# A change to a kernel

A Trainium2 kernel in raw Bass. Each change is traced through the code before it is run; then its result is given, and at the end why.

## The inputs

From the reference program:

~~~python
D_MODEL = 2048
BATCH = 1
SEQ = 512
DEPTH = 1
DEC_BATCH = 8
DEC_SEQ = 8
PAST_LEN = 2048
PAGE_SIZE = 128
D_CONV = D_MODEL // 2
CONV_GROUPS = 8
CONV_W = 31
HEAD_DIM = 128
N_HEADS = (D_MODEL // 2) // HEAD_DIM
N_KV_HEADS = 2
D_ATTN = N_HEADS * HEAD_DIM
D_MIX = D_CONV + D_ATTN
KV_W = N_KV_HEADS * HEAD_DIM
N_IDX_HEADS = 16
IDX_DIM = 64
TOPK_MAX = 256
Q_BLOCK = 128
ROPE_THETA = 10000.0
D_FF = 5632
FFN_CONV_W = 3
EPS = 1e-6
IN_SIZES = [D_CONV, D_CONV, D_ATTN, KV_W, KV_W, N_IDX_HEADS * IDX_DIM, IDX_DIM, N_IDX_HEADS]
IN_SPLITS = [sum(IN_SIZES[:i + 1]) for i in range(len(IN_SIZES) - 1)]
N_IN = sum(IN_SIZES)
kernel_name = 'hymba_conformer_dsa_convffn_step'
_drawn_inputs = setup_inputs
def setup_inputs(seed: int = 0) -> dict:
    key = jax.random.key(seed)
    ks = jax.random.split(key, 32)
    f32 = jnp.float32
    nrm = lambda k, shp, s: jax.random.normal(k, shp, f32) * s
    n_pages = PAST_LEN // PAGE_SIZE
    n_used = DEC_BATCH * n_pages
    n_pool = n_used + max(1, n_used // 4)
    page_table = jax.random.permutation(ks[0], n_pool)[:n_used].reshape(DEC_BATCH, n_pages).astype(jnp.int32)
    D = D_MODEL
    return {
        'x_prompt': nrm(ks[1], (BATCH, SEQ, D), 1.0),
        'x_sample': nrm(ks[2], (DEC_BATCH, DEC_SEQ, D), 1.0),
        'cache_k': nrm(ks[3], (DEPTH, n_pool, PAGE_SIZE, N_KV_HEADS, HEAD_DIM), 1.0),
        'cache_v': nrm(ks[4], (DEPTH, n_pool, PAGE_SIZE, N_KV_HEADS, HEAD_DIM), 1.0),
        'cache_kidx': nrm(ks[5], (DEPTH, n_pool, PAGE_SIZE, IDX_DIM), 1.0),
        'state_conv': nrm(ks[6], (DEPTH, DEC_BATCH, CONV_W - 1, D_CONV), 0.5),
        'state_ffn': nrm(ks[7], (DEPTH, DEC_BATCH, FFN_CONV_W - 1, 2 * D_FF), 1.0),
        'page_table': page_table,
        'c_prompt': nrm(ks[8], (BATCH, D), 1.0),
        'c_sample': nrm(ks[9], (DEC_BATCH, D), 1.0),
        'norm1': 1.0 + nrm(ks[10], (DEPTH, D), 0.02),
        'w_ada': nrm(ks[11], (DEPTH, D, 6 * D), 0.5 * D ** -0.5),
        'b_ada': nrm(ks[12], (DEPTH, 6 * D), 0.02),
        'w_in': nrm(ks[13], (DEPTH, D, N_IN), D ** -0.5),
        'g_q': 1.0 + nrm(ks[14], (DEPTH, HEAD_DIM), 0.02),
        'g_k': 1.0 + nrm(ks[15], (DEPTH, HEAD_DIM), 0.02),
        'w_dw_a': nrm(ks[16], (DEPTH, CONV_W, D_CONV), CONV_W ** -0.5),
        'b_dw_a': nrm(ks[17], (DEPTH, D_CONV), 0.02),
        'gn_g': 1.0 + nrm(ks[18], (DEPTH, D_CONV), 0.02),
        'gn_b': nrm(ks[19], (DEPTH, D_CONV), 0.02),
        'g_o': 1.0 + nrm(ks[20], (DEPTH, HEAD_DIM), 0.02),
        'w_out': nrm(ks[21], (DEPTH, D_MIX, D), D_MIX ** -0.5),
        'norm2': 1.0 + nrm(ks[22], (DEPTH, D), 0.02),
        'w_up': nrm(ks[23], (DEPTH, D, 2 * D_FF), D ** -0.5),
        'w_dw_f': nrm(ks[24], (DEPTH, FFN_CONV_W, 2 * D_FF), FFN_CONV_W ** -0.5),
        'b_dw_f': nrm(ks[25], (DEPTH, 2 * D_FF), 0.02),
        'w_down': nrm(ks[26], (DEPTH, D_FF, D), D_FF ** -0.5),
    }
def setup_inputs(seed=0):
    import zlib
    import numpy as np
    out = dict(_drawn_inputs(seed))
    spreads = {}
    factors = {'g_q': 8.0,
     'g_k': 2.809,
     'b_dw_a': 8.0,
     'gn_g': 38.73,
     'gn_b': 37.044,
     'g_o': 27.162,
     'norm2': 7.809,
     'b_dw_f': 8.0}
    for name, (base, spread) in spreads.items():
        noise = np.random.default_rng([zlib.crc32(name.encode()), seed]).standard_normal(out[name].shape)
        drawn = base * np.exp(spread * noise) if base else spread * noise
        out[name] = __import__('jax').numpy.asarray(drawn.astype(out[name].dtype))
    for name, factor in factors.items():
        out[name] = (out[name] * factor).astype(out[name].dtype)
    return out
~~~

## The kernel

This version passes the check below. Parts that the changes do not touch are left out, as marked.

~~~python
import numpy as np
import concourse.bass as bass
from concourse import mybir
from contextlib import ExitStack
F32 = mybir.dt.float32
F32R = mybir.dt.float32r
BF16 = mybir.dt.bfloat16
I32 = mybir.dt.int32
ACT = mybir.ActivationFunctionType
ALU = mybir.AluOpType
AX = mybir.AxisListType
D, SEQ, DB, DS = 2048, 512, 8, 8
NS = DB * DS
T = SEQ + NS
TH = T // 2
KT = D // 128
PAGES, PG = 16, 128
PAST = PAGES * PG
POOL = 160
HD, NH, NKV = 128, 8, 2
NIH, IDXD = 16, 64
DFF = 5632
FT = DFF // 128
CW = 31
NC = 9
# ... lines 26 to 28 left out
NEW = PAST + DS
PADK = PAST + NS
K_PROMPT, K_DEC = 128, 256
# ... lines 32 to 38 stand in the diff
U_QKV = U_MIX + 8 * 12
U_ADB = U_QKV + 12 * 2
U_OUT = U_ADB + 8 * 8
U_FFN = U_OUT + 16 * 2
ADA1, ADA2, ADA3 = 64, 64, 64
def const_table():
    cols, parts, at = {}, [], 0
# ... lines 46 to 52 left out
    def rot(d, n):
        r = np.zeros((n, n), np.float32)
        for m in range(n):
            lo = m % d < d // 2
# ... lines 57 to 70 left out
    scale = IDXD ** -0.5 * NIH ** -0.5
# ... lines 72 to 97 left out
class Tally:
    def __init__(self, base, i=0, per=0):
        self.base, self.i, self.per = base, i, per
        self.whole = ADA1 if base < U_QKV else ADA1 + ADA2 if base < U_ADB else ADA1 + ADA2 + ADA3
        self.whole_per = 8 if U_MIX <= base < U_QKV else 0
    def slot(self, k, n):
        assert self.per % n == 0
        return (self.base + k) % n
    def turn(self, k, n):
        return (self.base + k) // n + self.i * (self.per // n)
    def index(self, k):
        return self.base - self.whole + k + self.i * (self.per - self.whole_per)
class Chain:
    def __init__(self, eng, sem):
        self.eng, self.sem, self.n, self.sym, self.held = eng, sem, 0, 0, 0
# ... lines 113 to 118 left out
    def hold(self, ins):
        self.raise_(ins)
        self.held = self.n
    def catch(self):
        self.eng.wait_ge(self.sem, self.held + self.sym)
    def enter(self, i, start, per):
        self.start_n, self.per = self.n, per
        self.sym = (i - start) * per
    def leave(self, turns):
        assert self.n - self.start_n == self.per, ("raises a turn", self.n - self.start_n, self.per)
        self.n = self.start_n + turns * self.per
        self.sym = 0
def layer_program(nc, x_prompt, x_sample, cache_k, cache_v, cache_kidx, state_conv, state_ffn, page_table,
# ... lines 132 to 134 left out
    V, A, G = nc.vector, nc.scalar, nc.gpsimd
    mm, tr = nc.tensor.matmul, nc.tensor.transpose
    ctx = ExitStack()
    with ctx:
        def sb(name, shape, dt=F32):
            return ctx.enter_context(nc.sbuf_tensor(name, shape, dt))
        def at(offset, name, shape, dt=F32):
            with ExitStack() as inner:
                if offset:
                    inner.enter_context(nc.sbuf_tensor(f"below_{name}", [128, offset // 4], F32))
                return inner.enter_context(nc.sbuf_tensor(name, shape, dt))
        def sem(name):
            return ctx.enter_context(nc.semaphore(name))
        ident_t = sb("ident", [128, 128])
        ident = ident_t[:, :]
# ... lines 150 to 154 left out
        vT = sb("vT", [128, 8, 128])
# ... lines 156 to 163 left out
        tmp = sb("tmp", [128, 2, T])
        sq = sb("sq", [128, 2, T])
# ... lines 166 to 172 stand in the diff
        b8 = sb("b8", [NS, 8])
        small = sb("small", [128, 8, 8])
        ptab = sb("ptab", [1, DB * PAGES], I32)
        Osb = tmp[:, :, :].rearrange("p a b -> p (a b)")[:, 0:1024]
        TB = T * 4
        XB = KT * TB
        XH = at(0, "XH", [128, KT, T], F32R)
        XL = at(XB, "XL", [128, KT, T], F32R)
        o_c = 2 * XB
        n_small = cols["small"][1]
        cst = at(o_c, "cst", [128, n_small])
        o_tab = o_c + -(-n_small * 4 // 32) * 32
# ... lines 185 to 188 left out
        o_w = -(-(o_sc + 6144 + NEW * 4) // 32) * 32
# ... lines 190 to 193 left out
        xT = at(o_w, "xT", [128, KT, T])
# ... lines 195 to 222 left out
        PTd = at(o_tab + PADK * 4, "PTd", [128, PAGES + 1, NS])
        Pm = at(65536, "Pm", [128, 2, 512])
# ... lines 225 to 239 stand in the diff
        def pair(n, rows=128):
            return ps_all[0:rows, n:n + 2, 0:TH]
# ... lines 242 to 245 left out
        def cc(name, rows=128):
# ... lines 247 to 250 left out
        B_DWA, GN_G, GN_B, G_Q, G_K, G_O = 32, 40, 48, 56, 57, 58
# ... lines 252 to 257 left out
        s_hi, s_lo, s_used, s_au = sem("s_hi"), sem("s_lo"), sem("s_used"), sem("s_au")
# ... lines 259 to 263 left out
        s_sq, s_ssq, s_sqr = sem("s_sq"), sem("s_ssq"), sem("s_sqr")
        s_adr, s_adt, s_ade = sem("s_adr"), sem("s_adt"), sem("s_ade")
        s_ht, s_hh, s_X = sem("s_ht"), sem("s_hh"), sem("s_X")
# ... lines 267 to 287 left out
        s_dq, s_dy = sem("s_dq"), sem("s_dy")
        s_dos, s_dosq = sem("s_dos"), sem("s_dosq")
        s_x2 = [sem(f"s_xb{n}") for n in range(2)]
        s_x2t, s_x2e = sem("s_x2t"), sem("s_x2e")
# ... lines 292 to 302 stand in the diff
        def rows(ap, tiles):
            return ap.rearrange("(k p) n -> p k n", k=tiles)
# ... lines 305 to 322 left out
        def _(sp):
            def taken(n):
                sp.wait_ge(s_lo, n + 1)
            def multiplied(n):
                sp.wait_ge(s_au, n + 1)
            def weight(u, k, src, width):
                sp.dma_start(raw[:, u.slot(k, 4), :].rearrange("p (k n) -> p k n", n=width), src)\
                    .then_inc(s_raw[u.slot(k, 4)], 16)
            def chunk(u, k, mat, col, width=128, before=None):
                for h in range(2):
                    if before:
                        before(h)
                    else:
                        taken(u.index(k + h) - 4)
                    s = u.slot(k + h, 4)
                    sp.dma_start(raw[:, s, 0:8 * width].rearrange("p (k n) -> p k n", n=width),
                                 rows(mat[h * 1024:h * 1024 + 1024, bass.ds(col, width)], 8)).then_inc(s_raw[s], 16)
# ... lines 340 to 416 left out
            sp.wait_ge(s_doe, DB)
            for n in range(5):
                w(sp, s_x2t, 4 * (n - 1))
                src = x_prompt[0, n * 128:n * 128 + 128, :] if n < 4 else x_sample.rearrange("b t d -> (b t) d")
                sp.dma_start(xN2[0:128 if n < 4 else NS, n % 2, :], src).then_inc(s_x2[n % 2], 16)
            for c in range(2):
                chunk(Tally(U_OUT), 2 * c, wout, 128 * c, before=lambda h: multiplied(ADA1 + ADA2 + ADA3 - 4 + 2 * c + h))
# ... lines 424 to 486 stand in the diff
            G.memset(csT[:, :, NC:], 0.0).then_inc(s_ready, 1)
            def lo(u, k, n, width=1024):
                for m in range(k, k + n):
                    pool.wait_ge(s_hi, u.index(m) + 1)
                    G.tensor_tensor(wlo[:, u.slot(m, 2), 0:width], raw[:, u.slot(m, 4), 0:width],
                                    whi[:, u.slot(m, 2), 0:width].bitcast(F32), ALU.subtract).then_inc(s_lo, 1)
# ... lines 493 to 499 left out
            with pool.Fori(0, 8) as i:
                lo(Tally(U_MIX, i, 12), 0, 4)
                pool.wait_ge(s_ae, i + 1)
                pool.dma_start(nconv_s[0, :, 22:30, bass.ds(i * 128, 128)], cvs[:, 0, :]).then_inc(s_ao, 16)
                pool.dma_start(nconv_p[0, 0, :, bass.ds(i * 128, 128)], cvs[0:30, 1, :]).then_inc(s_ao, 16)
            with pool.Fori(0, 6) as i:
                lo(Tally(U_QKV, i, 4), 0, 4)
            pool.wait_ge(s_used, Tally(U_OUT).index(0) + 2)
            for b in range(DB):
                w(pool, s_dv, b - 1)
# ... lines 510 to 519 stand in the diff
            a = cols["ident"][0]
            act.dma_start(ident, consts[:, a:a + 128]).then_inc(s_cst, 16)
# ... lines 522 to 535 left out
            for n in range(5):
                src = x_prompt[0, n * 128:n * 128 + 128, :] if n < 4 else x_sample.rearrange("b t d -> (b t) d")
# ... lines 538 to 545 left out
            def hi(u, k, n=1, width=1024):
                for m in range(k, k + n):
                    act.wait_ge(s_raw[u.slot(m, 4)], (u.turn(m, 4) + 1) * 16)
                    act.wait_ge(s_used, u.index(m) + 1)
                    A.activation(whi[:, u.slot(m, 2), 0:width], raw[:, u.slot(m, 4), 0:width], ACT.Copy)\
                        .then_inc(s_hi, 1)
# ... lines 552 to 655 left out
            for u in range(34):
# ... lines 657 to 664 left out
                S = (u // 8 + 1) * 128
# ... lines 666 to 681 left out
            act.wait_ge(s_doe, DB)
            for k in range(KT):
                src = convT[:, k, :] if k < 8 else qT[:, k - 8, :]
                A.activation(XH[:, k, :], src, ACT.Copy).then_inc(s_mh, 1)
            hi(Tally(U_OUT), 0, 4)
# ... lines 687 to 755 stand in the diff
            def unit(u, m, dst, k0, first, last, width=128, kts=8, nn=0, stride=None, opH=None, opL=None, inc=True,
                     operand_from=None):
                stride = stride or width
                s = u.slot(m, 2)
                for k in range(kts):
                    if operand_from is not None:
                        pe.wait_ge(s_X, operand_from + k0 + k + 1)
# ... lines 763 to 774 left out
            def gemm(u, k, slot, rows_=128, operand_from=None):
                for m in range(2):
                    pe.wait_ge(s_lo, u.index(k + m) + 1)
                    unit(u, k + m, pair(2 * slot, rows_), m * 8, m == 0, m == 1, width=rows_, opH=XHt, opL=XLt,
                         operand_from=operand_from)
# ... lines 780 to 1076 left out
            def d_logits(b):
                pe.wait_ge(s_kte, 8 * b + 8)
                for ch in range(5):
                    S = 512 if ch < 4 else NS
# ... lines 1081 to 1140 left out
            def sum_x1(k, slot):
                pe.wait_ge(s_sq, k + (KT + 1))
                for t in range(2):
                    ins = mm(bank(6 + t, 128, 0, TH), ones[:, :], sq[:, slot, t * TH:t * TH + TH],
                             start=isinstance(k, int) and k == 0, stop=isinstance(k, int) and k == KT - 1)
                ins.then_inc(s_ssq, 1)
# ... lines 1147 to 1219 stand in the diff
            dve.wait_ge(s_cst, 48)
            V.tensor_copy(identB[:, :], ident)
# ... lines 1222 to 1226 left out
            for n, r in enumerate([59, 96, 88, 128, 120, 88, 88, 88]):
                if n % 4 == 0:
                    dve.wait_ge(s_vTt, n // 4 + 1)
                last = V.tensor_copy(vT[:, n, 0:r], bank(7 if n < 4 else 6, 128, n % 4 * 128, n % 4 * 128 + r))
                if n % 4 == 3:
                    last.then_inc(s_vTe, 1)
# ... lines 1233 to 1243 stand in the diff
            def modulation(norm, sc):
                link(STT(modA[:, :, :], adaT[:, sc:sc + KT, :], 1.0, norm().unsqueeze(2).to_broadcast([128, KT, NC]),
                         ALU.add, ALU.mult))
            def operand(n0, sh, scaled):
                at0 = n0 * 2 * KT
                for k in range(KT + 1):
                    if scaled and k % 4 == 0 and k < KT:
# ... lines 1251 to 1257 stand in the diff
                        TS(t[:, 0:SEQ], src[:, 0:SEQ], modA[:, k, 0:1], adaT[:, sh + k, 0:1], ALU.mult, ALU.add)
                        link(TT(by8(t[:, SEQ:T]), by8(src[:, SEQ:T]), modA[:, k, 1:].unsqueeze(2).to_broadcast([128, DB, DS]),
# ... lines 1260 to 1269 left out
            for k in range(KT):
                last = TT(xT[:, k, :], xT[:, k, :], rstd[:, :], ALU.mult)
# ... lines 1272 to 1321 left out
            for n in range(48):
                j, h = n // 16, n % 16
                S = (j + 2) * 128
# ... lines 1325 to 1487 left out
            for s in range(32 + 4):
# ... lines 1489 to 1492 left out
                if 0 <= s - 1 < 32:
                    u = s - 1
                    S = (u // 8 + 1) * 128
# ... lines 1496 to 1550 left out
            for k in range(KT):
                src = convT[:, k, :] if k < 8 else qT[:, k - 8, :]
                dve.wait_ge(s_mh, k + 1)
# ... lines 1554 to 1566 stand in the diff
                link.catch()
                TT(row[:, SEQ:T], row[:, SEQ:T], yS[:, :], ALU.add).then_inc(s_out, 1)
                dve.wait_ge(s_out, done)
            with dve.Fori(0, 8) as i:
                link.enter(i, 0, 2)
                for c in range(2):
                    dve.wait_ge(s_used, Tally(U_OUT, i, 4).index(2 * c + 1) + 3)
                    residual(2 * i + c, c, 32, 2 * i + (c + 1), s_x1)
                link.leave(8)
            dve.wait_ge(s_x1, 16)
            modulation(n2, 64)
# ... lines 1578 to 1658 stand in the diff
_OUTS = [(1, SEQ, D), (DB, DS, D), (1, 1, SEQ, NKV, HD), (1, 1, SEQ, NKV, HD), (1, 1, SEQ, IDXD), (1, 1, CW - 1, D // 2),
         (1, 1, 2, 2 * DFF), (1, DB, DS, NKV, HD), (1, DB, DS, NKV, HD), (1, DB, DS, IDXD), (1, DB, CW - 1, D // 2),
# ... lines 1661 to 1676 left out
~~~

## The check

Each version is built for the chip and then run in the instruction-level simulator with its race detector on. The run must end, and the outputs must be finite and agree with the reference within bounds. A version can fail by a data race, a semaphore race, a deadlock, NaN or inf, wrong values, a read of memory that it has not written, or a refusal by the build. The simulator fills memory that was never written with NaN and refuses most reads of bytes that still belong to an earlier tile. The race detector takes semaphore waits and drains, with what follows from them, as order. Queue order serves between TensorE's matmuls and transposes, except in the row-tile case below; on another engine it does not order a compute instruction's write after an earlier compute instruction's read, whatever the distance. It also counts as data races, when nothing orders them, two engines on one PSUM bank and 32-partition quadrant, reads included; two matmuls from different row tiles of one tiling mode into one bank and quadrant; and two Pool instructions in which different Q7 cores both read or both write the same 16 partitions, the cores being counted from each operand's start partition. A wait on an engine's compute instruction covers its earlier compute instructions. Most reads of SBUF or PSUM bytes last written under another tensor's name are refused, padding included.

## Change 1, to the kernel above

~~~diff
--- before.py
+++ after.py
@@ -32,7 +32,8 @@
 OUTSIDE, TAKEN, TAKEN_LIM, BLOCKED = -1e38, -3e38, -2e38, -1e30
 SCORE_BANKS = (4, 6, 7)
 KID = 8
-NG, GT = 22, 2
+NG, GT = 11, 4
+SN_T = 11
 U_ADA = 0
 U_IDX = U_ADA + 8 * 8
 U_MIX = U_IDX + 9 * 2
@@ -166,7 +167,6 @@
         stage = sb("stage", [128, 512])
         rotG = sb("rotG", [128, 2, 128])
         yS = sb("yS", [128, NS])
-        uS = sb("uS", [128, 2, 2 * DB])
         kS = sb("kS", [NS, 128])
         dum = sb("dum", [128, 1])
         mx8 = sb("mx8", [128, 4, 8])
@@ -225,15 +225,21 @@
         PTs = at(65536 + 4096, "PTs", [128, 2, 512])
         qD = at(o_tab + PADK * 4 + 8192, "qD", [128, DB, NH, DS])
         xN2 = at(o_tab, "xN2", [128, 2, D])
-        gH = at(o_c, "gH", [128, 2, GT, T], F32R)
-        gL = at(o_c + 2 * GT * TB, "gL", [128, 2, GT, T], F32R)
-        o_f = o_w + KT * TB
+        o_x = o_w + 576
+        x1T = at(o_x, "x1T", [128, KT, T])
+        gH = at(o_c, "gH", [128, GT + 1, T], F32R)
+        gL = at(o_c + (GT + 1) * TB, "gL", [128, GT + 1, T], F32R)
+        o_f = o_x + KT * TB
         up = at(o_f, "up", [128, 2, 2 + SEQ])
         us = at(o_f + 4128, "us", [128, 2, DB, 2 + DS])
-        o_g = o_c + 4 * GT * TB
-        sN = at(o_g, "sN", [16, 2, GT * 128])
-        sF = at(o_g + 2048, "sF", [128, 2 * GT, 16])
-        fo = at(o_f + 4800, "fo", [16, 2, 2, GT * 128])
+        sF = at(o_f + 4800, "sF", [128, FT * 2, 2 * DB])
+        uS = at(o_f + 10432, "uS", [128, 2, 2 * GT, 2 * DB])
+        uP = at(o_f + 11456, "uP", [128, 2, 2 * GT, 2])
+        foS = at(o_f + 11584, "foS", [128, 2, 128])
+        foP = at(o_f + 12608, "foP", [4 * GT, 2, 128])
+        sN = at(o_tab, "sN", [128, SN_T * 128])
+        yst = [tmp[:, 0, 0:512], tmp[:, 1, 0:512], sq[:, 0, 0:512], sq[:, 1, 0:512]]
+        yss = stage[0:NS, :].rearrange("p (a c) -> p a c", c=128)
         ps_all = ctx.enter_context(nc.psum_tensor("ps", [128, 8, 512], F32))
         def bank(n, rows=128, c0=0, c1=512):
             return ps_all[0:rows, n, c0:c1]
@@ -292,11 +298,17 @@
         s_mh = sem("s_mh")
         s_x1 = sem("s_x1")
         s_sn, s_snt, s_sne = sem("s_sn"), sem("s_snt"), sem("s_sne")
-        s_g1, s_gl, s_gt, s_g, s_gh = sem("s_g1"), sem("s_gl"), sem("s_gt"), sem("s_g"), sem("s_gh")
-        s_uv, s_fot, s_foe, s_foo = sem("s_uv"), sem("s_fot"), sem("s_foe"), sem("s_foo")
-        s_yt, s_ye, s_yo = sem("s_yt"), sem("s_ye"), [sem("s_yo0"), sem("s_yo1")]
+        s_gl, s_gt, s_g, s_gh = sem("s_gl"), sem("s_gt"), sem("s_g"), sem("s_gh")
+        s_uv, s_t0, s_c3 = sem("s_uv"), sem("s_t0"), sem("s_c3")
+        s_up0 = sem("s_up0")
+        s_fot, s_foe, s_foo = sem("s_fot"), sem("s_foe"), [sem("s_foo0"), sem("s_foo1")]
+        s_yt, s_ye, s_yo = sem("s_yt"), sem("s_ye"), [sem(f"s_yo{n}") for n in range(4)]
         s_end = sem("s_end")
         block = ctx.enter_context(nc.Block())
+        def slot_of(par, j):
+            return j if j else GT * par
+        def by8(ap):
+            return ap.rearrange("p (b t) -> p b t", t=DS)
         def w(eng, s, v):
             if not isinstance(v, int) or v > 0:
                 eng.wait_ge(s, v)
@@ -424,63 +436,59 @@
             with sp.Fori(1, 8) as i:
                 for c in range(2):
                     chunk(Tally(U_OUT, i, 4), 2 * c, wout, i * 256 + 128 * c)
-            def up_units(u, k, g, q):
-                j, v = q // 2, q % 2
-                chunk(u, k, wup, g * (GT * 128) + (v * DFF + j * 128))
-            def state_load(g):
-                w(sp, s_snt, g)
+            def up_units(u, k, g, j, rows_of=None):
                 for v in range(2):
-                    sp.dma_start(sN[:, v, :], state_ffn[0].rearrange("b r c -> (b r) c")
-                                 [:, bass.ds(g * (GT * 128) + v * DFF, GT * 128)]).then_inc(s_sn, 16)
+                    def before(h):
+                        taken(u.index(k + 2 * v + h) - 4)
+                        if rows_of is not None and h + v == 0:
+                            rows_ready(rows_of)
+                    chunk(u, k + 2 * v, wup, g * (GT * 128) + (v * DFF + j * 128), before=before)
+            def down_unit(u, k, g, m):
+                taken(u.index(k) - 4)
+                weight(u, k, rows(wdn[bass.ds(g * (GT * 128), GT * 128), m * 256:m * 256 + 256], GT), 256)
             def rows_ready(g):
-                sp.wait_ge(s_foe, 2 * g + 2)
-            def down_unit(u, k, g, m, rows_of=None):
-                taken(u.index(k) - 4)
-                if rows_of is not None:
-                    rows_ready(rows_of)
-                weight(u, k, rows(wdn[bass.ds(g * (GT * 128), GT * 128), m * 512:m * 512 + 512], GT), 512)
-            def ffn_out(g):
+                sp.wait_ge(s_foe, g + 1)
+            def ffn_out(g, par):
                 for v in range(2):
                     cs = bass.ds(g * (GT * 128) + v * DFF, GT * 128)
-                    sp.dma_start(nffn_p[0, 0, :, cs], fo[0:2, 0, v, :]).then_inc(s_foo, 16)
-                    sp.dma_start(nffn_s[0].rearrange("b r c -> (b r) c")[:, cs], fo[:, 1, v, :]).then_inc(s_foo, 16)
-            for q in range(2):
-                up_units(Tally(U_FFN), 2 * q, 0, q)
-            sp.wait_ge(s_x1, KT)
-            state_load(0)
-            for q in range(2, 4):
-                up_units(Tally(U_FFN), 2 * q, 0, q)
-            def group(u, g):
-                state_load(g)
-                for q in range(4):
-                    up_units(u, 3 * q, g, q)
-                    down_unit(u, 3 * q + 2, g - 1, q, rows_of=g - 1 if q == 1 else None)
-                    if q == 1:
-                        ffn_out(g - 1)
-            with sp.Fori(0, 10) as r:
-                group(Tally(U_FFN + 8, r, 24), 2 * r + 1)
-                group(Tally(U_FFN + 20, r, 24), 2 * r + 2)
-            group(Tally(U_FFN + 8 + 240), 21)
-            for m in range(4):
-                down_unit(Tally(U_FFN + 8 + 252), m, 21, m)
-            rows_ready(21)
-            ffn_out(21)
-            for n in range(20):
-                tt, q = n // 4, n % 4
+                    sp.dma_start(nffn_s[0].rearrange("b r c -> (b r) c")[:, cs].rearrange("r (j c) -> j r c", c=128),
+                                 foS[64 * v:64 * v + 64, par, :]).then_inc(s_foo[par], 16)
+                    sp.dma_start(nffn_p[0, 0, :, cs].rearrange("r (j c) -> j r c", c=128),
+                                 foP[8 * v:8 * v + 8, par, :]).then_inc(s_foo[par], 16)
+            for h in range(8):
+                sp.dma_start(sN[16 * h:16 * h + 16, :], state_ffn[0].rearrange("b r c -> (b r) c")
+                             [:, h * SN_T * 128:(h + 1) * SN_T * 128]).then_inc(s_sn, 16)
+            for j in range(GT):
+                up_units(Tally(U_FFN), 4 * j, 0, j)
+            def group(u, g, par):
+                up_units(u, 0, g + 1, 0)
+                for m in range(8):
+                    down_unit(u, 4 + m, g, m)
+                up_units(u, 12, g + 1, 1)
+                up_units(u, 16, g + 1, 2, rows_of=g)
+                ffn_out(g, par)
+                up_units(u, 20, g + 1, 3)
+            with sp.Fori(0, 5) as r:
+                group(Tally(U_FFN + 16, r, 48), 2 * r, 0)
+                group(Tally(U_FFN + 40, r, 48), 2 * r + 1, 1)
+            for m in range(8):
+                down_unit(Tally(U_FFN + 256), m, 10, m)
+            rows_ready(10)
+            ffn_out(10, 0)
+            for n in range(KT):
                 sp.wait_ge(s_ye, n + 1)
-                if tt < 4:
-                    sp.dma_start(y_p[0, tt * 128:tt * 128 + 128, q * 512:q * 512 + 512], tmp[:, n % 2, 0:512])\
-                        .then_inc(s_yo[n % 2], 16)
-                else:
-                    sp.dma_start(y_s.rearrange("b t d -> (b t) d")[:, q * 512:q * 512 + 512], tmp[0:NS, n % 2, 0:512])\
-                        .then_inc(s_yo[n % 2], 16)
+                cs = slice(n * 128, n * 128 + 128)
+                sp.dma_start(y_p[0, :, cs].rearrange("(t p) c -> p t c", p=128),
+                             yst[n % 4].rearrange("p (t c) -> p t c", c=128)).then_inc(s_yo[n % 4], 16)
+                sp.dma_start(y_s.rearrange("b t d -> (b t) d")[:, cs], yss[:, n % 4, :]).then_inc(s_yo[n % 4], 16)
             sp.wait_ge(s_end, 16)
             sp.wait_ge(s_kio, 32)
             sp.wait_ge(s_ao, 8 * 32)
             sp.wait_ge(s_vo, 4 * 32)
-            sp.wait_ge(s_foo, NG * 64)
-            for n in range(2):
-                sp.wait_ge(s_yo[n], 160)
+            sp.wait_ge(s_foo[0], 6 * 64)
+            sp.wait_ge(s_foo[1], 5 * 64)
+            for n in range(4):
+                sp.wait_ge(s_yo[n], 4 * 32)
         @block.gpsimd
         def _(pool):
             G.memset(ones[:, :], 1.0).then_inc(s_ready, 1)
@@ -510,10 +518,10 @@
                 pages_of(pool, lambda k: Vp[:, b % 2, k, :], cache_v, b, 0, PAGES, s_vp[b % 2])
             with pool.Fori(0, 8) as i:
                 lo(Tally(U_OUT, i, 4), 0, 4)
-            lo(Tally(U_FFN), 0, 8)
-            with pool.Fori(0, 21) as i:
-                lo(Tally(U_FFN + 8, i, 12), 0, 12)
-            lo(Tally(U_FFN + 8 + 252), 0, 4)
+            with pool.Fori(0, 2) as i:
+                lo(Tally(U_FFN, i, 8), 0, 8)
+            with pool.Fori(0, 31) as i:
+                lo(Tally(U_FFN + 16, i, 8), 0, 8)
         @block.scalar
         def _(act):
             act.dma_start(cst[:, :], consts[:, 0:n_small]).then_inc(s_cst, 16)
@@ -687,69 +695,121 @@
             def square_x1(k, slot):
                 act.wait_ge(s_x1, k + 1)
                 act.wait_ge(s_ssq, k + (KT - 1))
-                A.activation(sq[:, slot, :], xT[:, bass.ds(k, 1), :].rearrange("p a t -> p (a t)"), ACT.Square).then_inc(s_sq, 1)
+                A.activation(sq[:, slot, :], x1T[:, bass.ds(k, 1), :].rearrange("p a t -> p (a t)"), ACT.Square).then_inc(s_sq, 1)
             with act.Fori(1, 8) as i:
                 for c in range(2):
                     hi(Tally(U_OUT, i, 4), 2 * c, 2)
                     square_x1(2 * i + (c - 2), c)
+            for half in range(2):
+                act.wait_ge(s_snt, half + 1)
+                if half == 0:
+                    A.activation(sF[:, :, :].rearrange("p (h i) r -> p i h r", i=SN_T)[:, 0:8],
+                                 ps_all[:, 4:6, :].rearrange("p a (i h r) -> p (a i) h r", h=8, r=16), ACT.Copy).then_inc(s_sne, 1)
+                else:
+                    A.activation(sF[:, :, :].rearrange("p (h i) r -> p i h r", i=SN_T)[:, 8:11],
+                                 bank(4, 128, 0, 384).rearrange("p (i h r) -> p i h r", h=8, r=16), ACT.Copy).then_inc(s_sne, 1)
             square_x1(KT - 2, 0)
             square_x1(KT - 1, 1)
             act.wait_ge(s_ssq, 2 * KT)
             A.activation(halves(rstd[:, :]), pair(6), ACT.Sqrt, bias=eps[:, 0:1], scale=1.0 / D).then_inc(s_sqr, 1)
             hi(Tally(U_FFN), 0, 2)
             operand_hi(1)
-            def fo_rows(g, j):
-                act.wait_ge(s_fot, 2 * g + j + 1)
-                if j == 0:
-                    w(act, s_foo, 64 * g)
-                for v in range(2):
-                    A.activation(fo[0:2, 0, v, j * 128:j * 128 + 128], bank(5, 2, v * 256, v * 256 + 128), ACT.Copy)
-                    last = A.activation(fo[0:16, 1, v, j * 128:j * 128 + 128], bank(5, 16, v * 256 + 128, v * 256 + 256),
-                                        ACT.Copy)
-                last.then_inc(s_foe, 1)
+            def up_evac(u, k, g, j, v):
+                e = 8 * g + 2 * j + v
+                ch = g * GT + (j + v * FT)
+                act.wait_ge(s_used, u.index(k) + 3)
+                w(act, s_c3, e - 1)
+                s_ = by8(bank(2 * v + 1, 128, SEQ - TH, TH))
+                A.activation(up[:, v, 2:2 + TH], bank(2 * v, 128, 0, TH), ACT.Copy)
+                A.activation(up[:, v, 2 + TH:], bank(2 * v + 1, 128, 0, SEQ - TH), ACT.Copy)
+                A.activation(us[:, v, :, 2:], s_, ACT.Copy)
+                A.activation(us[:, v, :, 0:2], sF[:, bass.ds(ch, 1), :].rearrange("p a (b r) -> p (a b) r", r=2), ACT.Copy)\
+                    .then_inc(s_uv, 1)
+                act.wait_ge(s_uv, e + 1)
+                if v == 1:
+                    w(act, s_gt, 4 * g + j)
+                bias, tap = vT[:, 2, bass.ds(ch, 1)], vT[:, 5, bass.ds(ch, 1)]
+                A.activation(tmp[:, v, 0:SEQ], up[:, v, 0:SEQ], ACT.Identity, bias=bias, scale=tap)
+                A.activation(by8(tmp[:, v, SEQ:T]), us[:, v, :, 0:DS], ACT.Identity, bias=bias, scale=tap).then_inc(s_t0, 1)
             def silu_gate(g, j):
-                act.wait_ge(s_g1, 2 * g + j + 1)
+                e = 8 * g + 2 * j
+                act.wait_ge(s_c3, e + 1)
+                w(act, s_gh, 4 * g + j)
                 A.activation(sq[:, 0, :], tmp[:, 0, :], ACT.Silu).then_inc(s_gl, 1)
-            def g_hi(g, j, par):
-                act.wait_ge(s_gt, 2 * g + j + 1)
-                A.activation(gH[:, par, j, :], sq[:, 1, :], ACT.Copy).then_inc(s_gh, 1)
-            def group_end(g, par):
-                fo_rows(g, 1)
-                g_hi(g, 1, par)
-            def group(u, g, par, down=True):
-                n = 3 if down else 2
-                if down:
-                    hi(u, 0, 2)
-                    group_end(g - 1, 1 - par)
-                    hi(u, 2, 1)
-                hi(u, n, 2)
-                silu_gate(g, 0)
-                if down:
-                    hi(u, 5, 1)
-                hi(u, 2 * n, 2)
-                fo_rows(g, 0)
-                g_hi(g, 0, par)
-                if down:
-                    hi(u, 8, 1)
-                hi(u, 3 * n, 2)
-                silu_gate(g, 1)
-                if down:
-                    hi(u, 11, 1)
-            group(Tally(U_FFN), 0, 0, down=False)
-            with act.Fori(0, 10) as r:
-                group(Tally(U_FFN + 8, r, 24), 2 * r + 1, 1)
-                group(Tally(U_FFN + 20, r, 24), 2 * r + 2, 0)
-            group(Tally(U_FFN + 8 + 240), 21, 1)
-            hi(Tally(U_FFN + 8 + 252), 0, 2)
-            group_end(21, 1)
-            hi(Tally(U_FFN + 8 + 252), 2, 2)
-            for n in range(20):
-                if n % 2:
-                    act.wait_ge(s_yt, n + 1)
-                    w(act, s_yo[1], 16 * (n // 2))
-                    act.wait_ge(s_ye, n)
-                    r_ = 128 if n < 16 else NS
-                    A.activation(tmp[0:r_, 1, 0:512], bank(4 + n % 4, r_), ACT.Copy).then_inc(s_ye, 1)
+            def g_hi(g, j, slot):
+                act.wait_ge(s_gt, 4 * g + j + 1)
+                A.activation(gH[:, slot, :], sq[:, 1, :], ACT.Copy).then_inc(s_gh, 1)
+            def fo_rows(g, par):
+                act.wait_ge(s_fot, g + 1)
+                w(act, s_foo[par], (g - par) * 32)
+                A.activation(foS[:, par, :], bank(5, 128, 0, 128), ACT.Copy)
+                A.activation(foP[:, par, :], bank(5, 16, 128, 256), ACT.Copy).then_inc(s_foe, 1)
+            def up_pair(u, k, g, j, first=False):
+                hi(u, k + 1)
+                hi(u, k + 2)
+                hi(u, k + 3)
+                up_evac(u, k + 1, g, j, 0)
+                hi(u, k + 4)
+                silu_gate(g, j)
+            act.wait_ge(s_up0, 1)
+            u = Tally(U_FFN)
+            for j in range(GT):
+                if j:
+                    hi(u, 4 * j + 1)
+                    up_evac(u, 4 * j - 1, 0, j - 1, 1)
+                    hi(u, 4 * j + 2)
+                    g_hi(0, j - 1, slot_of(0, j - 1))
+                else:
+                    hi(u, 2)
+                hi(u, 4 * j + 3)
+                up_evac(u, 4 * j + 1, 0, j, 0)
+                hi(u, 4 * j + 4)
+                silu_gate(0, j)
+            def group(u, g, par):
+                before = Tally(u.base - 24, u.i, u.per) if u.base > U_FFN + 16 else None
+                for j in range(GT):
+                    k = 8 + 4 * j if j else 0
+                    at_ = k - 1 if j != 1 else 3
+                    hi(u, k + 1)
+                    if j != 1:
+                        up_evac(u, k - 1, g if j == 0 else g + 1, GT - 1 if j == 0 else j - 1, 1)
+                    hi(u, k + 2)
+                    if j != 1:
+                        g_hi(g if j == 0 else g + 1, GT - 1 if j == 0 else j - 1, slot_of(par if j == 0 else 1 - par, GT - 1 if j == 0 else j - 1))
+                    hi(u, k + 3)
+                    up_evac(u, k + 1, g + 1, j, 0)
+                    hi(u, k + 4)
+                    silu_gate(g + 1, j)
+                    if j == 0:
+                        hi(u, 5)
+                        up_evac(u, 3, g + 1, 0, 1)
+                        hi(u, 6)
+                        g_hi(g + 1, 0, slot_of(1 - par, 0))
+                        for m in range(7, 10):
+                            hi(u, m)
+                        fo_rows(g, par)
+                        for m in range(10, 13):
+                            hi(u, m)
+            with act.Fori(0, 5) as r:
+                group(Tally(U_FFN + 16, r, 48), 2 * r, 0)
+                group(Tally(U_FFN + 40, r, 48), 2 * r + 1, 1)
+            u = Tally(U_FFN + 256)
+            hi(u, 1)
+            up_evac(u, -1, 10, 3, 1)
+            g_hi(10, 3, 3)
+            fo_rows(10, 0)
+            def y_rows(n):
+                act.wait_ge(s_yt, n + 1)
+                w(act, s_yo[n % 4], 32 * (n // 4))
+                A.activation(yst[n % 4], bank(n % 2), ACT.Copy)
+                A.activation(yss[:, n % 4, :], bank(4 + n % 2, NS, 0, 128), ACT.Copy).then_inc(s_ye, 1)
+            for m in range(2, 8):
+                hi(u, m)
+                if m >= 4:
+                    y_rows(2 * m - 8)
+                    y_rows(2 * m - 7)
+            for n in range(8, KT):
+                y_rows(n)
         @block.tensor
         def _(pe):
             pe.sem_inc(s_used, 2)
@@ -1147,73 +1207,77 @@
             out_turn(1)
             with pe.Fori(2, 8) as i:
                 out_turn(i)
+            pe.wait_ge(s_sn, 128)
+            for i in range(SN_T):
+                if i == 8:
+                    pe.wait_ge(s_sne, 1)
+                ins = tr(bank(4 + i % 8 // 4, 128, i % 4 * 128, i % 4 * 128 + 128), sN[:, i * 128:i * 128 + 128], ident)
+                if i in (7, SN_T - 1):
+                    ins.then_inc(s_snt, 1)
             sum_x1(KT - 2, 0)
             sum_x1(KT - 1, 1)
-            def state_rows(g, j):
-                pe.wait_ge(s_uv, 4 * g + 2 * j + 2)
-                w(pe, s_foe, 2 * g + j)
-                for v in range(2):
-                    tr(bank(5, 2, v * 256, v * 256 + 128), up[:, v, SEQ:], ident)
-                    ins = tr(bank(5, 16, v * 256 + 128, v * 256 + 256), uS[:, v, :], ident)
-                ins.then_inc(s_fot, 1)
-            def down(u, k, g, par, m, tail=False):
-                gh = lambda kk, t: gH[:, par, kk, t * TH:t * TH + TH]
-                gl = lambda kk, t: gL[:, par, kk, t * TH:t * TH + TH]
+            def state_rows(g, par):
+                pe.wait_ge(s_c3, 8 * g + 8)
+                w(pe, s_foe, g)
+                tr(bank(5, 128, 0, 128), uS[:, par, :, :].rearrange("p q r -> p (q r)"), ident)
+                tr(bank(5, 4 * GT, 128, 256), uP[:, par, :, :].rearrange("p q r -> p (q r)"), ident).then_inc(s_fot, 1)
+            def up_gemm(u, k, g, j, v, operand_from=None):
+                e = 8 * g + 2 * j + v
+                w(pe, s_uv, e - 1)
+                gemm(u, k, v, operand_from=operand_from)
+            def down(u, k, g, par, m):
+                gh = lambda kk, t: gH[:, slot_of(par, kk), t * TH:t * TH + TH]
+                gl = lambda kk, t: gL[:, slot_of(par, kk), t * TH:t * TH + TH]
                 pe.wait_ge(s_lo, u.index(k) + 1)
-                for nn in range(4):
-                    n = 4 * m + nn
-                    if nn == 0 and not tail:
-                        pe.wait_ge(s_uv, 4 * (g + 1) + m)
-                    else:
-                        pe.wait_ge(s_dy, 16 * g + (n + 1))
-                    ins = unit(u, k, pair(6 if nn % 2 else 2 * (1 - m % 2)), 0, True, True, width=128, kts=GT, nn=nn,
-                               stride=512, opH=gh, opL=gl, inc=(nn == 3))
-                    if nn < 3:
+                for nn in range(2):
+                    n = 2 * m + nn
+                    pe.wait_ge(s_dy, 16 * g + n + 1)
+                    if n == 1 and not isinstance(g, int):
+                        pe.wait_ge(s_uv, 8 * g + 10)
+                    ins = unit(u, k, pair(2 if nn else 6), 0, True, True, width=128, kts=GT, nn=nn,
+                               stride=256, opH=gh, opL=gl, inc=(nn == 1))
+                    if nn == 0:
                         ins.then_inc(s_dq, 1)
-            def group(u, g, par, with_down=True):
-                pe.wait_ge(s_sn, 32 * (g + 1))
-                w(pe, s_sne, g)
-                for j in range(GT):
-                    for v in range(2):
-                        ins = mm(bank(4, 128, (2 * j + v) * 16, (2 * j + v) * 16 + 16), sN[:, v, j * 128:j * 128 + 128],
-                                 ident[0:16, 0:16], start=True, stop=True)
-                ins.then_inc(s_snt, 1)
-                for q in range(4):
-                    if with_down:
-                        pe.wait_ge(s_dy, 16 * g + (4 * q - 15))
-                        if q == 0:
-                            pe.wait_ge(s_uv, 4 * g - 1)
-                        gemm(u, 3 * q, q % 2)
-                        if q == 0:
-                            pe.wait_ge(s_g, 2 * g)
-                        down(u, 3 * q + 2, g - 1, 1 - par, q)
-                    else:
-                        w(pe, s_uv, q - 1)
-                        gemm(u, 2 * q, q % 2, operand_from=2 * KT if q == 0 else None)
-                    if q % 2:
-                        state_rows(g, q // 2)
-            group(Tally(U_FFN), 0, 0, False)
-            with pe.Fori(0, 10) as r:
-                group(Tally(U_FFN + 8, r, 24), 2 * r + 1, 1)
-                group(Tally(U_FFN + 20, r, 24), 2 * r + 2, 0)
-            group(Tally(U_FFN + 248), 21, 1)
+            def group(u, g, par):
+                up_gemm(u, 0, g + 1, 0, 0)
+                up_gemm(u, 2, g + 1, 0, 1)
+                pe.wait_ge(s_g, 4 * g + 4)
+                for m in range(8):
+                    down(u, 4 + m, g, par, m)
+                    if m == 3:
+                        state_rows(g, par)
+                for j in range(1, GT):
+                    if j == 1:
+                        pe.wait_ge(s_dy, 16 * g + 18)
+                    up_gemm(u, 8 + 4 * j, g + 1, j, 0)
+                    up_gemm(u, 10 + 4 * j, g + 1, j, 1)
+            for j in range(GT):
+                up_gemm(Tally(U_FFN), 4 * j, 0, j, 0, operand_from=2 * KT if j == 0 else None)
+                up_gemm(Tally(U_FFN), 4 * j + 2, 0, j, 1)
+            with pe.Fori(0, 5) as r:
+                group(Tally(U_FFN + 16, r, 48), 2 * r, 0)
+                group(Tally(U_FFN + 40, r, 48), 2 * r + 1, 1)
+            def y_tr(n):
+                pe.wait_ge(s_dy, 16 * 10 + n + 3)
+                w(pe, s_ye, n - 1)
+                for t in range(4):
+                    tr(bank(n % 2, 128, t * 128, t * 128 + 128), x1T[:, n, t * 128:t * 128 + 128], ident)
+                tr(bank(4 + n % 2, NS, 0, 128), x1T[:, n, SEQ:T], ident).then_inc(s_yt, 1)
+            pe.wait_ge(s_uv, 88)
             pe.wait_ge(s_g, 44)
-            for m in range(4):
-                down(Tally(U_FFN + 260), m, 21, 1, m, True)
-            pe.wait_ge(s_dy, NG * KT + 2)
-            pe.wait_ge(s_foe, 2 * NG)
-            for n in range(20):
-                tt, q = n // 4, n % 4
-                r = 128 if tt < 4 else NS
-                w(pe, s_ye, n - 3)
-                for j in range(4):
-                    ins = tr(bank(4 + n % 4, r, j * 128, j * 128 + 128), xT[:, 4 * q + j, tt * 128:tt * 128 + r], ident)
-                ins.then_inc(s_yt, 1)
+            state_rows(10, 0)
+            pe.wait_ge(s_foe, 11)
+            for m in range(8):
+                down(Tally(U_FFN + 256), m, 10, 0, m)
+                if m >= 1:
+                    y_tr(2 * m - 2)
+                    y_tr(2 * m - 1)
+            y_tr(14)
+            y_tr(15)
         @block.vector
         def _(dve):
             link = Chain(dve, s_dve)
             TT, TS, STT = V.tensor_tensor, V.tensor_scalar, V.scalar_tensor_tensor
-            by8 = lambda ap: ap.rearrange("p (b t) -> p b t", t=DS)
             dve.sem_inc(s_dy, 2)
             V.memset(eps[:, 0:1], EPS).then_inc(s_ready, 1)
             V.memset(eps[:, 1:2], HD * EPS).then_inc(s_ready, 1)
@@ -1233,11 +1297,11 @@
             dve.wait_ge(s_vTe, 2)
             TS(rotG[:, 0, :], cc("rot128"), v0(G_Q), None, ALU.mult)
             TS(rotG[:, 1, :], cc("rot128"), v0(G_K), None, ALU.mult)
-            def x_in(n, bk, s_in, s_out):
+            def x_in(n, bk, s_in, s_out, to=xT):
                 tt, q = n // 4, n % 4
                 r = 128 if tt < 4 else NS
                 dve.wait_ge(s_in, n + 1)
-                V.tensor_copy(xT[:, 4 * q:4 * q + 4, tt * 128:tt * 128 + r],
+                V.tensor_copy(to[:, 4 * q:4 * q + 4, tt * 128:tt * 128 + r],
                               bank(bk).rearrange("p (j t) -> p j t", j=4)[:, :, 0:r]).then_inc(s_out, 1)
             for n in range(20):
                 x_in(n, n % 4, s_xt, s_xe)
@@ -1251,7 +1315,7 @@
                         dve.wait_ge(s_ade, 5 + k // 4)
                     if k < KT:
                         t = tmp[:, k % 2, :]
-                        src = xT[:, k, :]
+                        src = xT[:, k, :] if scaled else x1T[:, k, :]
                         if not scaled:
                             link(TT(t, src, rstd[:, :], ALU.mult))
                             src = t
@@ -1554,13 +1618,13 @@
                 TT(XL[:, k, :], src, XH[:, k, :].bitcast(F32), ALU.subtract).then_inc(s_X, 1)
             dve.wait_ge(s_X, 2 * KT)
             for n in range(20):
-                x_in(n, 4 + n % 4, s_x2t, s_x2e)
+                x_in(n, 4 + n % 4, s_x2t, s_x2e, x1T)
             dve.wait_ge(s_x2e, 20)
             def residual(n, slot, gate, done, s_out):
                 a, b_ = bank(2 * slot, 128, 0, TH), bank(2 * slot + 1, 128, 0, SEQ - TH)
                 gp = adaT[:, bass.ds(n + gate, 1), 0:1].rearrange("p a c -> p (a c)")
                 gs = adaT[:, bass.ds(n + gate, 1), 1:NC].rearrange("p a c -> p (a c)").unsqueeze(2).to_broadcast([128, DB, DS])
-                row = xT[:, bass.ds(n, 1), :].rearrange("p a t -> p (a t)")
+                row = x1T[:, bass.ds(n, 1), :].rearrange("p a t -> p (a t)")
                 link.hold(TT(by8(yS[:, :]), by8(bank(2 * slot + 1, 128, SEQ - TH, TH)), gs, ALU.mult))
                 STT(row[:, 0:TH], a, gp, row[:, 0:TH], ALU.mult, ALU.add)
                 STT(row[:, TH:SEQ], b_, gp, row[:, TH:SEQ], ALU.mult, ALU.add)
@@ -1578,81 +1642,72 @@
             dve.wait_ge(s_sqr, 12)
             link(V.reciprocal(rstd[:, :], rstd[:, :]))
             operand(1, 48, False)
-            V.memset(up[:, :, 0:2], 0.0)
+            V.memset(up[:, :, 0:2], 0.0).then_inc(s_up0, 1)
             dve.wait_ge(s_x2e, 20)
-            def conv3(g, j, v):
+            def conv3(g, j, v, par):
+                e = 8 * g + 2 * j + v
                 ch = g * GT + (j + v * FT)
-                bias = vT[:, 2, bass.ds(ch, 1)]
                 tap = lambda k: vT[:, 5 + k, bass.ds(ch, 1)]
                 pa, sa = tmp[:, v, 0:SEQ], by8(tmp[:, v, SEQ:T])
-                link.hold(TS(pa, up[:, v, 0:SEQ], tap(0), bias, ALU.mult, ALU.add))
-                link(TS(sa, us[:, v, :, 0:DS], tap(0), bias, ALU.mult, ALU.add))
+                dve.wait_ge(s_t0, e + 1)
+                if j == 0 and v == 0:
+                    w(dve, s_fot, g - 1)
                 link.hold(STT(pa, up[:, v, 1:1 + SEQ], tap(1), pa, ALU.mult, ALU.add))
                 link(STT(sa, us[:, v, :, 1:1 + DS], tap(1), sa, ALU.mult, ALU.add))
-                link.hold(STT(pa, up[:, v, 2:2 + SEQ], tap(2), pa, ALU.mult, ALU.add))
-                last = STT(sa, us[:, v, :, 2:2 + DS], tap(2), sa, ALU.mult, ALU.add)
-                if v == 0:
-                    last.then_inc(s_g1, 1)
+                V.tensor_copy(uS[:, par, v * GT + j, :].rearrange("p (b r) -> p b r", r=2), us[:, v, :, DS:])
+                V.tensor_copy(uP[:, par, v * GT + j, :], up[:, v, SEQ:])
+                STT(pa, up[:, v, 2:2 + SEQ], tap(2), pa, ALU.mult, ALU.add)
+                STT(sa, us[:, v, :, 2:2 + DS], tap(2), sa, ALU.mult, ALU.add).then_inc(s_c3, 1)
+                if v == 1:
+                    dve.wait_ge(s_c3, e + 1)
+            def gate(g, j):
+                dve.wait_ge(s_gl, 4 * g + j + 1)
+                TT(sq[:, 1, :], sq[:, 0, :], tmp[:, 1, :], ALU.mult).then_inc(s_gt, 1)
+            def gate_lo(g, j, slot):
+                dve.wait_ge(s_gh, 4 * g + j + 1)
+                TT(gL[:, slot, :], sq[:, 1, :], gH[:, slot, :].bitcast(F32), ALU.subtract).then_inc(s_g, 1)
+            def pair_turn(g, j, par):
+                conv3(g, j, 0, par)
+                conv3(g, j, 1, par)
+                gate(g, j)
+                gate_lo(g, j, slot_of(par, j))
+            def down_out(u, k, g, n):
+                if n % 2 == 0:
+                    dve.wait_ge(s_dq, 8 * g + (n // 2 + 1))
                 else:
-                    link(last)
-            def up_out(done, g, j, v):
-                q = 2 * j + v
-                dve.wait_ge(s_used, done + 3)
-                w(dve, s_fot, 2 * g + j)
-                V.tensor_copy(up[:, v, 2:2 + TH], bank(2 * v, 128, 0, TH))
-                V.tensor_copy(up[:, v, 2 + TH:], bank(2 * v + 1, 128, 0, SEQ - TH))
-                V.tensor_copy(us[:, v, :, 0:2], sF[:, q, :].rearrange("p (b r) -> p b r", r=2))
-                s_ = by8(bank(2 * v + 1, 128, SEQ - TH, TH))
-                V.tensor_copy(uS[:, v, :].rearrange("p (b r) -> p b r", r=2), s_[:, :, DS - 2:])
-                V.tensor_copy(us[:, v, :, 2:], s_).then_inc(s_uv, 1)
-                dve.wait_ge(s_uv, 4 * g + q + 1)
-            def gate(g, j, par):
-                dve.wait_ge(s_gl, 2 * g + j + 1)
-                TT(sq[:, 1, :], sq[:, 0, :], tmp[:, 1, :], ALU.mult).then_inc(s_gt, 1)
-                dve.wait_ge(s_gh, 2 * g + j + 1)
-                TT(gL[:, par, j, :], sq[:, 1, :], gH[:, par, j, :].bitcast(F32), ALU.subtract).then_inc(s_g, 1)
-            def group_end(g, par):
-                conv3(g, 1, 1)
-                gate(g, 1, par)
-            def group(u, g, par, with_down=True):
-                if with_down:
-                    group_end(g - 1, 1 - par)
-                dve.wait_ge(s_snt, g + 1)
-                V.tensor_copy(sF[:, :, :], bank(4, 128, 0, 2 * GT * 16).rearrange("p (q r) -> p q r", r=16)).then_inc(s_sne, 1)
-                dve.wait_ge(s_sne, g + 1)
-                for q in range(4):
-                    j, v = q // 2, q % 2
-                    up_out(u.index((3 if with_down else 2) * q + 1), g, j, v)
-                    if with_down:
-                        down_out(u, 3 * q + 2, g - 1, q)
-                    if q < 3:
-                        conv3(g, j, v)
-                    if q == 1:
-                        gate(g, 0, par)
-            def down_out(u, k, g, m):
-                for nn in range(4):
-                    n = 4 * m + nn
-                    if nn < 3:
-                        dve.wait_ge(s_dq, 12 * g + (3 * m + nn + 1))
-                    else:
-                        dve.wait_ge(s_used, u.index(k) + 3)
-                    residual(n, 3 if nn % 2 else 1 - m % 2, 80, 16 * g + (n + 3), s_dy)
-            group(Tally(U_FFN), 0, 0, False)
-            with dve.Fori(0, 10) as r:
-                link.enter(r, 0, 76)
-                group(Tally(U_FFN + 8, r, 24), 2 * r + 1, 1)
-                group(Tally(U_FFN + 20, r, 24), 2 * r + 2, 0)
-                link.leave(10)
-            group(Tally(U_FFN + 248), 21, 1)
-            group_end(21, 1)
-            for m in range(4):
-                down_out(Tally(U_FFN + 260), m, 21, m)
-            for n in range(0, 20, 2):
-                dve.wait_ge(s_yt, n + 1)
-                w(dve, s_yo[0], 16 * (n // 2))
-                w(dve, s_ye, n)
-                r_ = 128 if n < 16 else NS
-                V.tensor_copy(tmp[0:r_, 0, 0:512], bank(4 + n % 4, r_)).then_inc(s_ye, 1)
+                    dve.wait_ge(s_used, u.index(k + n // 2) + 3)
+                residual(n, 1 if n % 2 else 3, 80, 16 * g + (n + 3), s_dy)
+            for j in range(GT):
+                if j < GT - 1:
+                    pair_turn(0, j, 0)
+                else:
+                    conv3(0, j, 0, 0)
+            def group(u, g, par):
+                conv3(g, GT - 1, 1, par)
+                gate(g, GT - 1)
+                gate_lo(g, GT - 1, GT - 1)
+                conv3(g + 1, 0, 0, 1 - par)
+                down_out(u, 4, g, 0)
+                conv3(g + 1, 0, 1, 1 - par)
+                down_out(u, 4, g, 1)
+                gate(g + 1, 0)
+                down_out(u, 4, g, 2)
+                gate_lo(g + 1, 0, slot_of(1 - par, 0))
+                for n in range(3, 16):
+                    down_out(u, 4, g, n)
+                pair_turn(g + 1, 1, 1 - par)
+                pair_turn(g + 1, 2, 1 - par)
+                conv3(g + 1, 3, 0, 1 - par)
+            with dve.Fori(0, 5) as r:
+                link.enter(r, 0, 64)
+                group(Tally(U_FFN + 16, r, 48), 2 * r, 0)
+                group(Tally(U_FFN + 40, r, 48), 2 * r + 1, 1)
+                link.leave(5)
+            conv3(10, 3, 1, 0)
+            gate(10, 3)
+            gate_lo(10, 3, 3)
+            for n in range(16):
+                down_out(Tally(U_FFN + 256), 0, 10, n)
 _INS = ['x_prompt', 'x_sample', 'cache_k', 'cache_v', 'cache_kidx', 'state_conv', 'state_ffn', 'page_table',
         'c_prompt', 'c_sample', 'norm1', 'w_ada', 'b_ada', 'w_in', 'g_q', 'g_k', 'w_dw_a', 'b_dw_a', 'gn_g', 'gn_b',
         'g_o', 'w_out', 'norm2', 'w_up', 'w_dw_f', 'b_dw_f', 'w_down']
~~~

### Trace

1. Diff in order.
 - NG, GT become 11, 4; SN_T is 11. Persistent `uS` goes.
 - Map: `x1T` at o_w+576; `gH`/`gL` get 5 slots; `sF`, `uS`, `uP`, `foS`, `foP` follow `o_f`; `sN` at o_tab; `yst`, `yss` alias `tmp`, `sq`, `stage`.
 - Semaphores: s_t0, s_c3, s_up0, two s_foo, four s_yo; s_g1 goes.
 - SP: eight `sN` loads, groups of 24 units, column-wise y stores. Pool: 2x8 + 31x8 units.
 - ACT: state evacuation, `up_evac` with tap 0, new hi order, all y rows. PE: state transposes in banks 4/5, `state_rows`, `down` in pairs 6/2, `y_tr`. DVE: shorter `conv3`, `down_out`, link period 64.

2. Unit counts. SP and PE: 16 + 10·24 + 8 = 264. Pool: 16 + 248 = 264. ACT: hi 0,1, then 2..16; each group hi(1..12), 13..24; tail 1..7. The last group's hi(24) is tail unit 0. Per 48 divides by 2 and 4, so slots stay fixed. The counts agree.

3. Layout. `gH` is 5·2304 = 11520 bytes, with `gL` ending at o_c+23040. o_w is at least o_tab+14368 by its own formula; `gL` is written only after `sN` was transposed. After `o_f`: up 4112 (<4128), us to 4768, sF 4800+5632 = 10432, uS to 11456, uP to 11584, foS to 12608, foP to 13632. No overlap. The end grows by about 5.9 KB, including the 576 shift; the total cannot be formed, since the other allocations are left out.

4. State load. `sN` row 16h+r holds channel tile h·11+i. Tiles 0..3 go to bank 4, 4..7 to bank 5, 8..10 to bank 4 after `s_sne` 1. Eight DMAs give 128 and PE waits for 128, the full count. The ACT view `p (h i) r -> p i h r` lands tile h·11+i, which `ch = g*GT + (j+v*FT)` reads. Does anything order ACT's own read of `sF` after its second write? `square_x1` raises s_sq later on ACT, PE waits for it, and ACT waits `s_ssq` 2·KT. That chain closes it. Overwriting `xN2` by `sN` follows `taken` waits, which follow s_lo, s_hi and s_used of out units issued after the x transposes.

5. `x1T`. `x_in(..., x1T)` writes all rows (20 blocks), and residual, square_x1, operand(unscaled) and y_tr read `x1T`. No printed later read uses `xT`.

6. Up PSUM. Evacuation e=8g+2j+v takes pair 2v. PE waits `s_uv` e-1, so evacuation e-2 is done. At g+1, j=0, v=1 the wait is 8g+8. Down n=1 reuses pair 2 and waits `s_uv` 8g+10, which is evacuation 8g+9; for g=10 the preceding wait is 88. Up j=1 waits `s_dy` 16g+18, the last residual. Down n waits 16g+n+1 = residual n-2. Banks close.

7. ACT hazards in `up_evac`. `up[:, v]` is rewritten after `s_c3` ≥ e-1, conv e-2, which itself waited s_t0 and so covers ACT's earlier tap read. RAW on `up` closes by `s_uv` e+1. `tmp[:,1]` needs the gate: `s_gt` 4g+j. `tmp[:,0]` was read by the Silu: before each v=0 evacuation stands g_hi with s_gt, and the gate waited s_gl. The first trip reads columns 0:2 of `up`, memset by DVE; `s_up0` closes that and the earlier use of `tmp` by operand.

8. DVE hazards. conv3: one hold and one link cover both halves before tap 2. After v=1 `s_c3` e+1 is waited, which also covers the previous gate_lo's read of `sq[:,1]` before gate rewrites it. Silu's rewrite of `sq[:,0]` waits s_gh, itself after s_gt. `uS`/`uP` parity: conv3 at j=v=0 waits `s_fot` g-1, i.e. state_rows(g-2).

9. gH slots: j=0 uses 0 or 4, j≥1 uses 1..3. Slot 1 for g+1 is written after its up gemm, which PE issues after every down of g. PE reads after `s_g` 4g+4. Closed for gL too.

10. Link period. Eight conv3 per group at two raises give 16, sixteen residuals give 16; two groups make 64, as `enter(r, 0, 64)` states. The old formula gives 22+16 = 38, doubled 76, confirming the counting.

11. Deadlock, group start. ACT: hi1, evac -1, hi2 (unit 0 used; PE needed s_uv 8g+7, met), g_hi, hi3, evac 1, hi4 (unit 2; s_uv 8g+8, met), silu, hi5, evac 3, hi6 (unit 4; PE needs s_uv 8g+10, met). g_hi(g+1,0) needs DVE's gate, behind down_out 0 and 1, which need unit 4 only. down_out 2 needs unit 5, whose hi5 was done. DVE's gate_lo needs g_hi, no longer blocked. fo_rows after hi9 needs state_rows after unit 7: available. hi14 needs unit 12, after all residuals: available. A middle group, g=5, has the same relative values.

12. State rows out. Partition q·16+r for foS, v halves 64v; foP 8 rows per v. `s_foo[par]` wait (g-par)·32 equals 64 per earlier group of that parity; g=10 gives 320 = 5·64. Totals 6·64 and 5·64 match. The source is [64,128] and the destination [4,16,128], same order and element count; the printed lines state no shape rule of the builder.

13. Tail. PE: down 0, down 1, y_tr 0/1, down 2, y_tr 2/3 needing s_ye 1/2. ACT: hi4 needs unit 2, issued before y_tr 2; then y_rows 0/1. hi5 needs unit 3, after y_tr 3, whose s_ye 2 is met. hi7 and rows 6/7 follow likewise. Banks 0/1 and 4/5 are free (s_uv 88, s_foe 11). `sq[:,1]` at n=3 is free, since s_yt follows PE's s_g 44. s_yo waits 32·(n//4), total 128 each.

14. Is `stage` still read by an old DMA when ACT writes `yss`? Its former users are left out, so this cannot be settled; very long chains separate them.

15. The new access of most risk is ACT's rewrite of `tmp` and `up` beside DVE's convolution; `w(act, s_c3, e - 1)` with `w(act, s_gt, 4 * g + j)` closes it. No fault was found in the printed lines. The remainder is space, the DMA shapes and `stage`. The forecast is a pass.

Verdict before the run: it passes the check (chance of passing: 75 in 100).

### Result

The version passed the check.

## Why change 1 passed

A near version failed with a data race:

~~~text
RaceCondition: Single-core race (core 0)
READ(up) without proper synchronization with prior op WRITE(up) which is DVE instruction #1616, but this READ is only synchronized with DVE instructions through #1615.
Prior Instruction I-20733 : DVE Memset wait:S[s_X]>=48 out=[dt.float32@up_set:[[1028, 128], [514, 2], [1, 2]]] mode=Const constant=0 
Current Instruction I-8027 : ACT Activation wait:S[s_uv]>=1 out=[dt.float32@tmp_set:[[1152, 128], [1, 512]]] in=[dt.float32@up_set:[[1028, 128], [1, 512]], dt.float32@vT_set+256:[[1024, 128], [1, 1]], dt.float32@vT_set+640:[[1024, 128], [1, 1]], 0] func=ActivationFunctionType.Identity 
~~~

From that version to this one (the hunks that bear on the fault; 7 others are left out):

~~~diff
--- before.py
+++ after.py
@@ -301,4 +301,5 @@
         s_gl, s_gt, s_g, s_gh = sem("s_gl"), sem("s_gt"), sem("s_g"), sem("s_gh")
         s_uv, s_t0, s_c3 = sem("s_uv"), sem("s_t0"), sem("s_c3")
+        s_up0 = sem("s_up0")
         s_fot, s_foe, s_foo = sem("s_fot"), sem("s_foe"), [sem("s_foo0"), sem("s_foo1")]
         s_yt, s_ye, s_yo = sem("s_yt"), sem("s_ye"), [sem(f"s_yo{n}") for n in range(4)]
@@ -744,4 +752,5 @@
                 hi(u, k + 4)
                 silu_gate(g, j)
+            act.wait_ge(s_up0, 1)
             u = Tally(U_FFN)
             for j in range(GT):
@@ -1635,5 +1643,5 @@
             link(V.reciprocal(rstd[:, :], rstd[:, :]))
             operand(1, 48, False)
-            V.memset(up[:, :, 0:2], 0.0)
+            V.memset(up[:, :, 0:2], 0.0).then_inc(s_up0, 1)
             dve.wait_ge(s_x2e, 20)
             def conv3(g, j, v, par):
~~~

The easiest place to break was the first read of `up` on ScalarE. Change 1 moves tap 0 off VectorE: `up_evac` reads `up[:, v, 0:SEQ]`, whose columns 0:2 no evacuation writes. They come only from DVE's `V.memset(up[:, :, 0:2], 0.0)`. At e = 0 the wait on `s_c3` is empty, and `s_uv` >= 1 is raised by ACT itself. The way back to DVE is through the operand (`s_X`, then PE's `s_used`), likely the reason ACT was ordered only through #1615; the memset is #1616, issued after the last `s_X` increment.

The near version lacked the `s_up0` increment and wait, and the message names exactly this pair: Memset of `up`, Activation reading `up` into `tmp`. Here `.then_inc(s_up0, 1)` sits on the memset and `act.wait_ge(s_up0, 1)` precedes the first pair. In the kernel before the change DVE made the tap 0 read, and its own `dve.wait_ge(s_uv, 4 * g + q + 1)`, on a later DVE instruction, covered the memset.

The deciding rule is from the check: off TensorE, only waits and drains, with what follows from them, count as order. The overview page agrees that engines synchronise only through semaphores.

On a chip. No chip run of this version is shown, and a pass in the simulator leaves that open.

The trace in hindsight. The forecast was right. Step 7 decided it: it names columns 0:2, the DVE memset and `s_up0`. Step 15 then calls the later `tmp` and `up` rewrites the greatest risk, though the near run broke at the first read.

Step 3 is false in "The end grows by about 5.9 KB, including the 576 shift": the old end of the tensors after `o_f` is 4800 + 4096 = 8896, the new one 13632, so the end of these tensors moves by 4736 + 576 = 5312 bytes from the base of the map; the persistent `uS` that goes takes 128 bytes off below it.

Step 3 also bounds `o_w` from `o_tab` with `o_sc` in left-out lines, and step 14 rests on left-out users of `stage`. The pass settles for the check the doubts on space, the DMA shapes of `ffn_out` and `stage`.

To carry over. When a read moves to another engine, list every writer of the bytes it covers, one-time pad memsets included, and find on the first trip a wait that reaches each; a semaphore raised before the memset does not cover it.
